# Interleaving the hidden-state and memory sums of squares with the final layer norm of the first block

A Trainium2 kernel in raw Bass, reviewed for correctness before it was run.

## The reference

~~~python
import math
import jax, jax.numpy as jnp
from jax import lax
import numpy as np
D_MODEL = 1024
BATCH = 1
SEQ = 512
DEPTH = 2
N_A_LAYERS = DEPTH // 2
N_B_LAYERS = DEPTH - N_A_LAYERS
HG_HEADS = 8
HG_DIM = D_MODEL // HG_HEADS
HG_CHUNK = 32
SW_Q_HEADS = 16
SW_KV_HEADS = 4
SW_HEAD_DIM = D_MODEL // SW_Q_HEADS
SW_GROUP = SW_Q_HEADS // SW_KV_HEADS
SW_WINDOW = 128
REL_BUCKETS = 32
REL_MAX_DIST = 128
FFN_DIM = 2816
CONV_WIDTH = 3
ALPHA = (2.0 * DEPTH) ** 0.25
BETA = (8.0 * DEPTH) ** -0.25
LN_EPS = 1e-5
RMS_EPS = 1e-6
def layer_norm(x, g, b):
    xf = x.astype(jnp.float32)
    mu = xf.mean(-1, keepdims=True)
    var = jnp.square(xf - mu).mean(-1, keepdims=True)
    y = (xf - mu) * lax.rsqrt(var + LN_EPS) * g.astype(jnp.float32) + b.astype(jnp.float32)
    return y.astype(x.dtype)
def hgrn2_chunkwise(q, k, v, log_f):
    B, S, H, Dk = q.shape
    Dv = v.shape[-1]
    n = S // HG_CHUNK
    def chunks(a):
        return a.reshape(B, n, HG_CHUNK, H, a.shape[-1]).transpose(1, 0, 3, 2, 4)
    qc, kc, vc = chunks(q), chunks(k), chunks(v)
    bc = jnp.cumsum(chunks(log_f), axis=3)
    causal = jnp.tril(jnp.ones((HG_CHUNK, HG_CHUNK), dtype=bool))[:, :, None]
    def step(state, inp):
        q_, k_, v_, b_ = inp
        o_inter = jnp.einsum('bhtk,bhkv->bhtv', q_ * jnp.exp(b_), state)
        diff = b_[:, :, :, None, :] - b_[:, :, None, :, :]
        decay = jnp.where(causal, jnp.exp(jnp.minimum(diff, 0.0)), 0.0)
        scores = jnp.einsum('bhtsk,bhsk->bhts', q_[:, :, :, None, :] * decay, k_)
        o = o_inter + jnp.einsum('bhts,bhsv->bhtv', scores, v_)
        b_last = b_[:, :, -1, :]
        k_dec = k_ * jnp.exp(b_last[:, :, None, :] - b_)
        state = jnp.exp(b_last)[..., None] * state + jnp.einsum('bhsk,bhsv->bhkv', k_dec, v_)
        return state, o
    state0 = jnp.zeros((B, H, Dk, Dv), jnp.float32)
    _, o = lax.scan(step, state0, (qc, kc, vc, bc))
    return o.transpose(1, 0, 3, 2, 4).reshape(B, S, H, Dv)
def hgrn2_mixer(h, w_in, lower_bound, g_norm_w, w_out):
    B, S, D = h.shape
    q, f, i, g = jnp.split(h @ w_in, 4, axis=-1)
    def heads(a):
        return a.reshape(B, S, HG_HEADS, HG_DIM).astype(jnp.float32)
    lb = lower_bound.astype(jnp.float32).reshape(HG_HEADS, HG_DIM)
    fg = lb + (1.0 - lb) * jax.nn.sigmoid(heads(f))
    o = hgrn2_chunkwise(jax.nn.silu(heads(q)), 1.0 - fg, heads(i), jnp.log(fg))
    o = o * lax.rsqrt(jnp.mean(jnp.square(o), -1, keepdims=True) + RMS_EPS)
    o = o * g_norm_w.astype(jnp.float32) * jax.nn.silu(heads(g))
    return o.reshape(B, S, D).astype(h.dtype) @ w_out
def t5_causal_bucket(dist):
    exact = REL_BUCKETS // 2
    d = jnp.maximum(dist, 1).astype(jnp.float32)
    log_b = exact + (jnp.log(d / exact) / math.log(REL_MAX_DIST / exact)
                     * (REL_BUCKETS - exact)).astype(jnp.int32)
    return jnp.where(dist < exact, dist, jnp.minimum(log_b, REL_BUCKETS - 1))
def banded_bias_and_mask(rel_table, n_blocks):
    t = jnp.arange(SW_WINDOW)[:, None] + SW_WINDOW
    s = jnp.arange(2 * SW_WINDOW)[None, :]
    dist = t - s
    bias = rel_table[t5_causal_bucket(jnp.maximum(dist, 0))].transpose(2, 0, 1)
    band = (dist >= 0) & (dist < SW_WINDOW)
    has_prev = (jnp.arange(n_blocks) > 0)[:, None, None]
    mask = band[None] & (has_prev | (s >= SW_WINDOW)[None])
    return bias, mask
def swa_sink_mixer(h, k, v, w_q, sinks, bias, mask, w_out):
    B, S, D = h.shape
    nb = S // SW_WINDOW
    q = (h @ w_q).reshape(B, nb, SW_WINDOW, SW_KV_HEADS, SW_GROUP, SW_HEAD_DIM)
    def with_prev(a):
        ab = a.reshape(B, nb, SW_WINDOW, SW_KV_HEADS, SW_HEAD_DIM)
        prev = jnp.pad(ab, ((0, 0), (1, 0), (0, 0), (0, 0), (0, 0)))[:, :-1]
        return jnp.concatenate([prev, ab], axis=2)
    kk, vv = with_prev(k), with_prev(v)
    scale = SW_HEAD_DIM ** -0.5
    logits = jnp.einsum('bntgrd,bnsgd->bngrts', q, kk).astype(jnp.float32) * scale
    logits = logits + bias.astype(jnp.float32).reshape(SW_KV_HEADS, SW_GROUP, SW_WINDOW, 2 * SW_WINDOW)
    logits = jnp.where(mask[None, :, None, None], logits, -jnp.inf)
    sink = sinks.astype(jnp.float32).reshape(1, 1, SW_KV_HEADS, SW_GROUP, 1)
    m = jnp.maximum(logits.max(-1), sink)
    p = jnp.exp(logits - m[..., None])
    denom = p.sum(-1) + jnp.exp(sink - m)
    o = jnp.einsum('bngrts,bnsgd->bntgrd', p, vv.astype(jnp.float32))
    o = o / jnp.moveaxis(denom, -1, 2)[..., None]
    return o.reshape(B, S, D).astype(h.dtype) @ w_out
def conv_ffn(h, w_in, conv_w, conv_b, w_out):
    u = h @ w_in
    C = u.shape[-1]
    u = lax.conv_general_dilated(u, conv_w[:, None, :], window_strides=(1,),
                                 padding=[(CONV_WIDTH - 1, 0)],
                                 dimension_numbers=('NWC', 'WIO', 'NWC'),
                                 feature_group_count=C) + conv_b
    a, b = jnp.split(u, 2, axis=-1)
    return (jax.nn.silu(a) * b) @ w_out
def first_inputs(seed: int = 0) -> dict:
    key = jax.random.key(seed)
    ks = jax.random.split(key, 24)
    D, F = D_MODEL, FFN_DIM
    kv_dim = SW_KV_HEADS * SW_HEAD_DIM
    nrm = jax.random.normal
    x = nrm(ks[0], (BATCH, SEQ, D), jnp.float32)
    hgrn_w_in = nrm(ks[1], (N_A_LAYERS, D, 4 * D), jnp.float32) * D ** -0.5
    hgrn_w_in = hgrn_w_in.at[..., 2 * D:3 * D].multiply(BETA)
    hgrn_lb_logits = nrm(ks[2], (N_A_LAYERS + 1, D), jnp.float32) * 0.5
    hgrn_gnorm_w = 1.0 + 0.02 * nrm(ks[3], (N_A_LAYERS, HG_DIM), jnp.float32)
    hgrn_w_out = nrm(ks[4], (N_A_LAYERS, D, D), jnp.float32) * D ** -0.5 * BETA
    swa_w_q = nrm(ks[5], (N_B_LAYERS, D, D), jnp.float32) * D ** -0.5
    swa_sinks = nrm(ks[6], (N_B_LAYERS, SW_Q_HEADS), jnp.float32) * 0.5
    swa_w_out = nrm(ks[7], (N_B_LAYERS, D, D), jnp.float32) * D ** -0.5 * BETA
    shared_w_kv = nrm(ks[8], (D, 2 * kv_dim), jnp.float32) * D ** -0.5
    shared_w_kv = shared_w_kv.at[:, kv_dim:].multiply(BETA)
    rel_bias = nrm(ks[9], (REL_BUCKETS, SW_Q_HEADS), jnp.float32) * 0.5
    ffn_w_in = nrm(ks[10], (DEPTH, D, 2 * F), jnp.float32) * D ** -0.5 * BETA
    ffn_conv_w = nrm(ks[11], (DEPTH, CONV_WIDTH, 2 * F), jnp.float32) * CONV_WIDTH ** -0.5
    ffn_conv_b = nrm(ks[12], (DEPTH, 2 * F), jnp.float32) * 0.02
    ffn_w_out = nrm(ks[13], (DEPTH, F, D), jnp.float32) * F ** -0.5 * BETA
    ln_mix_g = 1.0 + 0.02 * nrm(ks[14], (DEPTH, D), jnp.float32)
    ln_mix_b = 0.02 * nrm(ks[15], (DEPTH, D), jnp.float32)
    ln_ffn_g = 1.0 + 0.02 * nrm(ks[16], (DEPTH, D), jnp.float32)
    ln_ffn_b = 0.02 * nrm(ks[17], (DEPTH, D), jnp.float32)
    return {"x": x, "hgrn_w_in": hgrn_w_in, "hgrn_lb_logits": hgrn_lb_logits,
            "hgrn_gnorm_w": hgrn_gnorm_w, "hgrn_w_out": hgrn_w_out,
            "swa_w_q": swa_w_q, "swa_sinks": swa_sinks, "swa_w_out": swa_w_out,
            "shared_w_kv": shared_w_kv, "rel_bias": rel_bias,
            "ffn_w_in": ffn_w_in, "ffn_conv_w": ffn_conv_w, "ffn_conv_b": ffn_conv_b,
            "ffn_w_out": ffn_w_out, "ln_mix_g": ln_mix_g, "ln_mix_b": ln_mix_b,
            "ln_ffn_g": ln_ffn_g, "ln_ffn_b": ln_ffn_b}
def first_block(x, hgrn_w_in, hgrn_lb_logits, hgrn_gnorm_w, hgrn_w_out,
              swa_w_q, swa_sinks, swa_w_out, shared_w_kv, rel_bias,
              ffn_w_in, ffn_conv_w, ffn_conv_b, ffn_w_out,
              ln_mix_g, ln_mix_b, ln_ffn_g, ln_ffn_b):
    B, S, D = x.shape
    n_blocks = S // SW_WINDOW
    lower_bounds = jnp.cumsum(jax.nn.softmax(hgrn_lb_logits.astype(jnp.float32), axis=0), axis=0)
    bias, mask = banded_bias_and_mask(rel_bias, n_blocks)
    h = x
    k_shared = v_shared = None
    for layer in range(DEPTH):
        if layer < N_A_LAYERS:
            mix = hgrn2_mixer(h, hgrn_w_in[layer], lower_bounds[layer],
                              hgrn_gnorm_w[layer], hgrn_w_out[layer])
        else:
            j = layer - N_A_LAYERS
            mix = swa_sink_mixer(h, k_shared, v_shared, swa_w_q[j], swa_sinks[j],
                                 bias, mask, swa_w_out[j])
        h = layer_norm(ALPHA * h + mix, ln_mix_g[layer], ln_mix_b[layer])
        ff = conv_ffn(h, ffn_w_in[layer], ffn_conv_w[layer], ffn_conv_b[layer], ffn_w_out[layer])
        h = layer_norm(ALPHA * h + ff, ln_ffn_g[layer], ln_ffn_b[layer])
        if layer == N_A_LAYERS - 1:
            k_flat, v_flat = jnp.split(h @ shared_w_kv, 2, axis=-1)
            k_shared = k_flat.reshape(B, S, SW_KV_HEADS, SW_HEAD_DIM)
            v_shared = v_flat.reshape(B, S, SW_KV_HEADS, SW_HEAD_DIM)
    return h
DEPTH_2 = 1
HEAD_DIM = 64
MIX_WIDTH = D_MODEL
POOL_WIDTH = MIX_WIDTH // 4
POOL_GROUPS = 4
POOL_GROUP_DIM = POOL_WIDTH // POOL_GROUPS
POOL_WINDOWS = (2, 4, 8, 16)
FOX_WIDTH = MIX_WIDTH // 2
FOX_HEADS = FOX_WIDTH // HEAD_DIM
MEM_HEADS = 4
MEM_WIDTH = MEM_HEADS * HEAD_DIM
N_MEM = 256
Q_BLOCK = 128
EPS = 1e-6
SPLIT_SIZES = (POOL_WIDTH, POOL_WIDTH, FOX_WIDTH, FOX_WIDTH, FOX_WIDTH, FOX_HEADS, FOX_WIDTH, MEM_WIDTH, MEM_WIDTH)
IN_WIDTH = sum(SPLIT_SIZES)
def rms_norm(x, g):
    xf = x.astype(jnp.float32)
    y = xf * lax.rsqrt(jnp.mean(xf * xf, axis=-1, keepdims=True) + EPS)
    return (y * g.astype(jnp.float32)).astype(x.dtype)
def split_cols(proj):
    parts, off = [], 0
    for w in SPLIT_SIZES:
        parts.append(proj[..., off:off + w])
        off += w
    return parts
def to_heads(t, n_heads):
    b, s, _ = t.shape
    return t.reshape(b, s, n_heads, HEAD_DIM).transpose(0, 2, 1, 3)
def from_heads(t):
    b, h, s, d = t.shape
    return t.transpose(0, 2, 1, 3).reshape(b, s, h * d)
def pool_mixer(u, w_pool, scale):
    b, s, _ = u.shape
    uf = u.reshape(b, s, POOL_GROUPS, POOL_GROUP_DIM).astype(jnp.float32)
    csum = jnp.cumsum(uf, axis=1)
    pos = jnp.arange(1, s + 1, dtype=jnp.float32)
    pooled = []
    for g, w in enumerate(POOL_WINDOWS):
        cg = csum[:, :, g]
        lag = jnp.pad(cg, ((0, 0), (w, 0), (0, 0)))[:, :s]
        count = jnp.minimum(pos, float(w))
        pooled.append((cg - lag) / count[None, :, None])
    pooled = jnp.stack(pooled, axis=2)
    d = (pooled - uf).astype(u.dtype)
    y = jnp.einsum('bsgc,gce->bsge', d, w_pool).reshape(b, s, POOL_WIDTH)
    return y * scale
def fox_attention(q, k, v, logf):
    b, h, s, dh = q.shape
    n_blocks = s // Q_BLOCK
    F = jnp.cumsum(logf.astype(jnp.float32), axis=-1)
    qb = q.reshape(b, h, n_blocks, Q_BLOCK, dh).transpose(2, 0, 1, 3, 4)
    Fb = F.reshape(b, h, n_blocks, Q_BLOCK).transpose(2, 0, 1, 3)
    pos_k = jnp.arange(s)
    scale = 1.0 / math.sqrt(dh)
    def block(args):
        qi, Fi, i = args
        logits = jnp.einsum('bhqd,bhkd->bhqk', qi, k).astype(jnp.float32) * scale
        logits = logits + Fi[..., None] - F[:, :, None, :]
        pos_q = i * Q_BLOCK + jnp.arange(Q_BLOCK)
        causal = pos_k[None, :] <= pos_q[:, None]
        logits = jnp.where(causal, logits, -1e30)
        p = jax.nn.softmax(logits, axis=-1)
        return jnp.einsum('bhqk,bhkd->bhqd', p.astype(v.dtype), v)
    out = lax.map(block, (qb, Fb, jnp.arange(n_blocks)))
    return out.transpose(1, 2, 0, 3, 4).reshape(b, h, s, dh)
def memory_attention(q, k, v):
    scale = 1.0 / math.sqrt(q.shape[-1])
    logits = jnp.einsum('bhqd,bhmd->bhqm', q, k).astype(jnp.float32) * scale
    p = jax.nn.softmax(logits, axis=-1)
    return jnp.einsum('bhqm,bhmd->bhqd', p.astype(v.dtype), v)
def second_inputs(seed: int = 0) -> dict:
    key = jax.random.key(seed)
    ks = jax.random.split(key, 16)
    f32 = jnp.float32
    x = jax.random.normal(ks[0], (BATCH, SEQ, D_MODEL), f32)
    mem = jax.random.normal(ks[1], (BATCH, N_MEM, D_MODEL), f32)
    norm_g = 1.0 + 0.02 * jax.random.normal(ks[2], (DEPTH_2, D_MODEL), f32)
    w_in = jax.random.normal(ks[3], (DEPTH_2, D_MODEL, IN_WIDTH), f32) * D_MODEL ** -0.5
    b_f = 1.0 + 4.0 * jax.random.uniform(ks[4], (DEPTH_2, FOX_HEADS), f32)
    w_pool = jax.random.normal(ks[5], (DEPTH_2, POOL_GROUPS, POOL_GROUP_DIM, POOL_GROUP_DIM), f32) * POOL_GROUP_DIM ** -0.5
    pool_scale = 1.0 + 0.02 * jax.random.normal(ks[6], (DEPTH_2, POOL_WIDTH), f32)
    fox_q_g = 1.0 + 0.02 * jax.random.normal(ks[7], (DEPTH_2, HEAD_DIM), f32)
    fox_k_g = 1.0 + 0.02 * jax.random.normal(ks[8], (DEPTH_2, HEAD_DIM), f32)
    mem_norm_g = 1.0 + 0.02 * jax.random.normal(ks[9], (DEPTH_2, D_MODEL), f32)
    w_mem_kv = jax.random.normal(ks[10], (DEPTH_2, D_MODEL, 2 * MEM_WIDTH), f32) * D_MODEL ** -0.5
    mem_q_g = 1.0 + 0.02 * jax.random.normal(ks[11], (DEPTH_2, HEAD_DIM), f32)
    mem_k_g = 1.0 + 0.02 * jax.random.normal(ks[12], (DEPTH_2, HEAD_DIM), f32)
    w_out = jax.random.normal(ks[13], (DEPTH_2, MIX_WIDTH, D_MODEL), f32) * MIX_WIDTH ** -0.5
    return {"x": x, "mem": mem, "norm_g": norm_g, "w_in": w_in, "b_f": b_f,
            "w_pool": w_pool, "pool_scale": pool_scale, "fox_q_g": fox_q_g,
            "fox_k_g": fox_k_g, "mem_norm_g": mem_norm_g, "w_mem_kv": w_mem_kv,
            "mem_q_g": mem_q_g, "mem_k_g": mem_k_g, "w_out": w_out}
def second_block(x, mem, norm_g, w_in, b_f, w_pool, pool_scale, fox_q_g, fox_k_g,
              mem_norm_g, w_mem_kv, mem_q_g, mem_k_g, w_out):
    for l in range(DEPTH_2):
        h = rms_norm(x, norm_g[l])
        proj = jnp.einsum('bsd,de->bse', h, w_in[l])
        u_a, g_a, q_b, k_b, v_b, f_b, g_b, q_m, g_m = split_cols(proj)
        y_a = pool_mixer(u_a, w_pool[l], pool_scale[l])
        q = rms_norm(to_heads(q_b, FOX_HEADS), fox_q_g[l])
        k = rms_norm(to_heads(k_b, FOX_HEADS), fox_k_g[l])
        v = to_heads(v_b, FOX_HEADS)
        logf = jax.nn.log_sigmoid((f_b + b_f[l]).astype(jnp.float32)).transpose(0, 2, 1)
        y_b = from_heads(fox_attention(q, k, v, logf))
        mem_n = rms_norm(mem, mem_norm_g[l])
        kv = jnp.einsum('bmd,de->bme', mem_n, w_mem_kv[l])
        k_m = rms_norm(to_heads(kv[..., :MEM_WIDTH], MEM_HEADS), mem_k_g[l])
        v_m = to_heads(kv[..., MEM_WIDTH:], MEM_HEADS)
        q_mh = rms_norm(to_heads(q_m, MEM_HEADS), mem_q_g[l])
        y_m = from_heads(memory_attention(q_mh, k_m, v_m))
        mixed = jnp.concatenate([y_a * jax.nn.silu(g_a),
                                 y_b * jax.nn.silu(g_b),
                                 y_m * jax.nn.silu(g_m)], axis=-1)
        x = x + jnp.einsum('bse,ed->bsd', mixed, w_out[l])
    return x
def setup_inputs(seed=0):
    out = dict(first_inputs(seed))
    for name, value in second_inputs(seed + 1).items():
        if name != "x":
            out[name + "_2"] = value
    return out
def reference(
    x, hgrn_w_in, hgrn_lb_logits, hgrn_gnorm_w, hgrn_w_out, swa_w_q, swa_sinks, swa_w_out,
    shared_w_kv, rel_bias, ffn_w_in, ffn_conv_w, ffn_conv_b, ffn_w_out, ln_mix_g, ln_mix_b,
    ln_ffn_g, ln_ffn_b, mem_2, norm_g_2, w_in_2, b_f_2, w_pool_2, pool_scale_2, fox_q_g_2,
    fox_k_g_2, mem_norm_g_2, w_mem_kv_2, mem_q_g_2, mem_k_g_2, w_out_2,
):
    x = first_block(
        x, hgrn_w_in, hgrn_lb_logits, hgrn_gnorm_w, hgrn_w_out, swa_w_q, swa_sinks, swa_w_out,
        shared_w_kv, rel_bias, ffn_w_in, ffn_conv_w, ffn_conv_b, ffn_w_out, ln_mix_g, ln_mix_b,
        ln_ffn_g, ln_ffn_b,
    )
    return second_block(
        x, mem_2, norm_g_2, w_in_2, b_f_2, w_pool_2, pool_scale_2, fox_q_g_2, fox_k_g_2,
        mem_norm_g_2, w_mem_kv_2, mem_q_g_2, mem_k_g_2, w_out_2,
    )
_drawn_inputs = setup_inputs
def setup_inputs(seed=0):
    import zlib
    import numpy as np
    out = dict(_drawn_inputs(seed))
    spreads = {}
    factors = {'hgrn_lb_logits': 4.292,
     'hgrn_gnorm_w': 8.0,
     'swa_sinks': 8.0,
     'rel_bias': 4.137,
     'ffn_conv_b': 8.0,
     'norm_g_2': 6.59,
     'pool_scale_2': 8.0,
     'fox_q_g_2': 8.0,
     'fox_k_g_2': 8.0,
     'mem_norm_g_2': 8.0,
     'mem_q_g_2': 8.0,
     'mem_k_g_2': 8.0}
    for name, (base, spread) in spreads.items():
        noise = np.random.default_rng([zlib.crc32(name.encode()), seed]).standard_normal(out[name].shape)
        drawn = base * np.exp(spread * noise) if base else spread * noise
        out[name] = __import__('jax').numpy.asarray(drawn.astype(out[name].dtype))
    for name, factor in factors.items():
        out[name] = (out[name] * factor).astype(out[name].dtype)
    return out
~~~

## The kernel before

This version passed the check below.

Parts that the change does not touch are left out, as marked.

~~~python
from contextlib import ExitStack
import numpy as np
import concourse.bass as bass
from concourse import mybir
F32 = mybir.dt.float32
F32R = mybir.dt.float32r
U32 = mybir.dt.uint32
ALU = mybir.AluOpType
ACT = mybir.ActivationFunctionType
AX_X = mybir.AxisListType.X
P = 128
D = 1024
KB = D // P
T = 512
TT = T // P
FFN = 2816
FB = FFN // P
DEPTH = 2
HEADS = 8
LEVELS = 7
SWH = 16
MEM = 256
ALPHA = (2.0 * DEPTH) ** 0.25
LN_EPS = 1e-5
RMS_EPS = 1e-6
NEG = -1e30
TINY = 2.0 ** -64
SCALE = 64 ** -0.5
BUCKETS = 32
POOL_WINDOWS = (2, 4, 8, 16)
N_HG = 0
N_HO = N_HG + 16
N_F0 = N_HO + 4
N_D0 = N_F0 + FB
N_KV = N_D0 + FB // 2
N_SQ = N_KV + 2
N_SO = N_SQ + 4
N_F1 = N_SO + 4
N_D1 = N_F1 + FB
N_MEM = N_D1 + FB // 2
N_FG = N_MEM + 2
N_UA = N_FG + 1
N_QM = N_UA + 1
N_GA = N_QM + 1
N_GM = N_GA + 1
N_FX = N_GM + 1
N_OUT = N_FX + 8
N_ALL = N_OUT + 4
PARAMS = [("lb", 16), ("gnorm", 1), ("conv_w", 264), ("conv_b", 88), ("mix_g", 16), ("mix_b", 16),
          ("ffn_g", 16), ("ffn_b", 16), ("norm_g", 8), ("mem_g", 8), ("pool_scale", 2),
          ("fox_qg", 1), ("fox_kg", 1), ("mem_qg", 1), ("mem_kg", 1), ("forget_b", 1)]
CONSTS = [("ident", P), ("mean", P), ("mean64", P), ("causal", P), ("carry", T), ("eps_ln", 1),
          ("eps_rms", 1), ("one", 1), ("inv_count", 2 * T)]
def columns(table):
    at, out = 0, {}
    for name, n in table:
        out[name] = (at, at + n)
        at += n
    return out, at
PCOL, NPAR = columns(PARAMS)
CCOL, NCON = columns(CONSTS)
def build(nc, stream, x_t, mem_t, params, consts, masks, sinks, rel_in, w_pool, out):
    bias_rows = nc.dram_tensor("bias_rows", (P, SWH, 2 * P), F32).ap()
    forget_rows = nc.dram_tensor("forget_rows", (8, T), F32).ap()
# ... lines 65 to 67 left out
    with ExitStack() as ctx:
        def sb(name, shape, dt=F32, scope=ctx):
            return scope.enter_context(nc.sbuf_tensor(name, shape, dt))
        def sem(name):
            return ctx.enter_context(nc.semaphore(name))
        H = sb("H", [P, KB, T])
        with ExitStack() as s:
            PL2 = sb("PL2", [P, 3, 2, T], F32, s)
            PT2 = sb("PT2", [P, 2, 2, T], F32, s)
            TO = sb("TO", [P, T], F32, s)
        AH = sb("AH", [P, KB, T], F32R)
        AL = sb("AL", [P, KB, T], F32R)
        RAW = [sb(f"RAW{s}", [P, 2048]) for s in range(2)]
        WH = [sb(f"WH{s}", [P, 2048], F32R) for s in range(2)]
        WL = [sb(f"WL{s}", [P, 2048], F32R) for s in range(2)]
        PAR = sb("PAR", [P, NPAR])
        CON = sb("CON", [P, NCON])
        MASK = sb("MASK", [P, 8, P])
        SINK = sb("SINK", [P, SWH])
        LB = sb("LB", [P, 4, 8])
        SMALL = sb("SMALL", [P, 4, 3, 4])
        PAD = sb("PAD", [P, 1])
        par = {k: PAR[:, a:b] for k, (a, b) in PCOL.items()}
        con = {k: CON[:, a:b] for k, (a, b) in CCOL.items()}
        CONVW = par["conv_w"].rearrange("p (l t a j) -> p l t a j", l=2, t=3, a=2)
        CONVB = par["conv_b"].rearrange("p (l a j) -> p l a j", l=2, a=2)
        NMAX, SUMS, SNK, RDEN = (SMALL[:, i] for i in range(4))
        with ExitStack() as s:
            sb("OH_HEAD", [P, 2, T], F32, s)
            SQH = sb("SQH", [P, 2, T], F32, s)
            RH = sb("RH", [P, 2, T], F32, s)
            PU = sb("PU", [P, 2, T], F32, s)
            sb("OL_HEAD", [P, 2, T], F32, s)
            PS = sb("PS", [P, 2, T], F32, s)
            PD = sb("PD", [P, 2, T], F32, s)
            TP = sb("TP", [P, T], F32, s)
            WP = sb("WP", [P, 2, P], F32, s)
        with ExitStack() as s:
            OH = sb("OH", [P, KB, T], F32R, s)
            OL = sb("OL", [P, KB, T], F32R, s)
            with ExitStack() as s1:
                one = lambda name: sb(name, [P, 2, T], F32, s1)
                E1, E2, KK, BB, EB, QQ, QI, KD = (one(n) for n in ("E1", "E2", "KK", "BB", "EB", "QQ", "QI", "KD"))
                DD = sb("DD", [P, 2, 2, T], F32, s1)
                QT = sb("QT", [P, 2, 2, T], F32, s1)
                KT_ = sb("KT_", [P, 2, 2, T], F32, s1)
                SS = sb("SS", [P, 2, TT, P], F32, s1)
                VV = sb("VV", [P, TT, 2 * P], F32, s1)
            with ExitStack() as s1:
                REL = sb("REL", [BUCKETS, SWH + 2 * P], F32, s1)
                ROWS = sb("ROWS", [SWH, 2 * P], F32, s1)
                ROWM = sb("ROWM", [SWH, 2 * P], F32, s1)
            with ExitStack() as s1:
                BIAS = sb("BIAS", [P, SWH, 2 * P], F32, s1)
                KT = sb("KT", [P, 2, T], F32, s1)
                VT = sb("VT", [P, TT, 2 * P], F32, s1)
                KC = sb("KC", [P, T], F32, s1)
                VC = sb("VC", [P, TT, P], F32, s1)
                QB = sb("QB", [P, 4, T], F32, s1)
                PL = sb("PL", [P, 3, 4, 2 * P], F32, s1)
                PT = sb("PT", [P, 2, 8, P], F32, s1)
            with ExitStack() as s1:
                MT = sb("MT", [P, KB, MEM], F32, s1)
                MH = sb("MH", [P, KB, MEM], F32R, s1)
                ML = sb("ML", [P, KB, MEM], F32R, s1)
                TN = sb("TN", [P, KB, T], F32, s1)
            with ExitStack() as s1:
                FBC = sb("FBC", [P, 8, T], F32, s1)
                KM = sb("KM", [P, 2, MEM], F32, s1)
                VM = sb("VM", [P, 2, MEM], F32, s1)
                QKN = sb("QKN", [P, 4, 2, T], F32, s1)
                VF = sb("VF", [P, 4, TT, P], F32, s1)
                SG = sb("SG", [P, KB, T], F32, s1)
                QMN = sb("QMN", [P, 2, T], F32, s1)
                FG_ = SG[0:8, 2:6]
        with ExitStack() as s:
            GH = sb("GH", [P, FB, T], F32R, s)
            GL = sb("GL", [P, FB, T], F32R, s)
            with ExitStack() as s1:
                CA = sb("CA", [P, 2, T], F32, s1)
                CB = sb("CB", [P, 2, T], F32, s1)
            with ExitStack() as s1:
                MEAN = sb("MEAN", [P, T], F32, s1)
                VAR = sb("VAR", [P, T], F32, s1)
        with ExitStack() as s:
            sb("BEHIND", [P, 48 * 256], F32, s)
            SQ = sb("SQ", [P, 4, T], F32, s)
            SY = sb("SY", [P, T], F32, s)
            SY2 = sb("SY2", [P, T], F32, s)
        bank = [ctx.enter_context(nc.psum_tensor(f"pair{i}", [P, 2, T], F32)) for i in range(4)]
        def bk(i):
            return bank[i // 2][:, i % 2]
        w_loaded = [sem("w_loaded0"), sem("w_loaded1")]
        w_hi, w_lo, w_used = sem("w_hi"), sem("w_lo"), sem("w_used")
        consts_in, rel_loaded, mem_loaded = sem("consts_in"), sem("rel_loaded"), sem("mem_loaded")
        x_loaded = [sem("x_loaded0"), sem("x_loaded1")]
        a_ready, ah_ready, o_ready, g_ready = sem("a_ready"), sem("ah_ready"), sem("o_ready"), sem("g_ready")
# ... lines 165 to 178 left out
        y_added, y2_added = sem("y_added"), sem("y2_added")
        h_ready, h_squared, h_summed, h_rstd, t_made = (sem(n) for n in ("h_ready", "h_squared", "h_summed", "h_rstd", "t_made"))
        m_squared, m_summed, m_rstd, tm_made = (sem(n) for n in ("m_squared", "m_summed", "m_rstd", "tm_made"))
        u_read, a_silu = sem("u_read"), sem("a_silu")
        kv_copied, qb_copied, group_copied = sem("kv_copied"), sem("qb_copied"), sem("group_copied")
# ... lines 184 to 191 left out
        def wcols(slot):
            return (WH[slot][:, :].rearrange("p (k c) -> p k c", k=8), WL[slot][:, :].rearrange("p (k c) -> p k c", k=8))
        def wrows(slot):
            return (WH[slot][:, :].rearrange("p (k c) -> p k c", k=2), WL[slot][:, :].rearrange("p (k c) -> p k c", k=2))
        def halves(ap, m):
            return ap.rearrange("p h (n w m) -> p (h n) w m", w=2, m=m)
        SW_UNITS = [("sw", b, (2 * h, 2 * h + 1)) for b in range(4) for h in range(2)]
        LAST_UNITS = [("fox", j, (n,)) for j in range(4) for n in range(TT)] + \
                     [("mem", 4 + b, (2 * h, 2 * h + 1)) for b in range(2) for h in range(2)]
        U_LAST = 2 * len(SW_UNITS)
        def rows_of(unit, buf, slot):
            kind, _, tiles = unit
            if kind == "fox":
                return buf[:, slot, :, 0:(tiles[0] + 1) * P]
            if kind == "mem":
                return buf[:, slot].rearrange("p x (t s) -> p x t s", t=2)
            return buf[:, slot].rearrange("p (x t) s -> p x t s", t=2)
        def per_row(unit, small, slot):
            if unit[0] == "fox":
                return small[:, slot, 0:2]
            return small[:, slot].rearrange("p (x t) -> p x t", t=2)
        def ends_pair(units, i):
            return i >= 0 and (i + 1 == len(units) or units[i + 1][1] != units[i][1])
        block = ctx.enter_context(nc.Block())
        @block.sync
# ... lines 217 to 241 left out
        def _(pe):
            def three(out_, wh, wl, xh, xl, start, stop):
                pe.matmul(out_, wh, xh, start=start, stop=False)
                pe.matmul(out_, wh, xl, start=False, stop=False)
                return pe.matmul(out_, wl, xh, start=False, stop=stop)
            def col_chunk(n, slot, banks, xh, xl, ms=(0, 1), ready=None, w=T, last=True, mid=None, ks=range(KB)):
                if ks[0] == 0:
# ... lines 249 to 286 left out
            def layer_sums(idx):
                def add(b, what, start=False, stop=False):
                    return pe.matmul(bk(b), con["mean"], what, start=start, stop=stop)
                pe.wait_ge(y_added, idx + 1)
                add(0, SY[:, :], start=True)
# ... lines 292 to 295 left out
                pe.wait_ge(y_squared, 8 * idx + 6)
                add(1, SQ[:, 1])
                pe.wait_ge(y_ready, 8 * idx + 8)
                add(0, H[:, 7], stop=True).then_inc(y_summed, 1)
                pe.wait_ge(y_squared, 8 * idx + 7)
                add(1, SQ[:, 2])
                pe.wait_ge(y_squared, 8 * idx + 8)
                add(1, SQ[:, 3], stop=True).then_inc(y_summed, 1)
            def early_projection(n0, j, ready, count):
                pe.wait_ge(ready, count)
# ... lines 306 to 312 left out
            def project_f(it, first=False):
                if not first:
                    pe.wait_ge(v_copied, it)
                col_chunk(N_HG + 4 * it, 0, (bk(0), bk(1)), AH, AL, ready=(a_ready, 0) if first else None)
            def hgrn(it, last):
# ... lines 318 to 343 left out
                for h in range(2):
                    for c in range(TT - 1):
                        mm = pe.transpose(bk(4 + h)[:, c * P:c * P + P], KD[:, h, c * P:c * P + P], con["ident"])
                mm.then_inc(kd_turned, 1)
                if not last:
                    project_f(it + 1)
                pe.wait_ge(kd_copied, it + 1)
# ... lines 351 to 365 left out
                def sums():
                    pe.wait_ge(o_squared, it + 1)
                    for h in range(2):
                        mm = pe.matmul(bk(6 + h), con["mean"], DD[:, 0, h], start=True, stop=True)
                    mm.then_inc(o_summed, 1)
                if last:
# ... lines 372 to 418 left out
            def attend(u0, units, query, key, value, PL, PT, pair_free, early=None):
                def keys_of(unit, n):
                    return {"sw": (max(n - 1, 0), min(n + 1, 2)), "fox": (0, n + 1), "mem": (0, 2)}[unit[0]]
                def score(i):
                    kind, b, tiles = units[i]
# ... lines 424 to 436 left out
                def turn(i):
# ... lines 438 to 442 left out
                    for t in range(len(tiles)):
                        for x in range(2):
                            src = rows[:, x] if kind == "fox" else rows[:, x, t]
                            for kb in range(tiles[0] + 1 if kind == "fox" else 2):
                                at = x * 4 + 2 * t + kb
                                mm = pe.transpose(bk(4 + at // 4)[:, at % 4 * P:at % 4 * P + P],
                                                  src[:, kb * P:kb * P + P], con["ident"])
                    mm.then_inc(p_turned, 1)
                def weigh(i):
# ... lines 452 to 470 left out
                        early(0)
                    turn(i)
                    if i:
                        weigh(i - 1)
                if early:
                    early(1)
                weigh(len(units) - 1)
            s0 = N_KV % 2
            col_chunk(N_KV, s0, (bk(2), bk(3)), AH, AL, ready=(a_ready, 16))
            tok_chunk(N_KV + 1, 1 - s0, [bk(4 + t // 2)[:, 256 * (t % 2):256 * (t % 2) + 256] for t in range(TT)], 0, 256, AH, AL)
            pe.wait_ge(kv_copied, 2)
            s0 = N_SQ % 2
            with pe.Fori(0, 2) as it:
                col_chunk(N_SQ + 2 * it, s0, (bk(0), bk(1)), AH, AL)
                col_chunk(N_SQ + 2 * it + 1, 1 - s0, (bk(2), bk(3)), AH, AL)
                pe.wait_ge(qb_copied, 2 * it + 2)
                pe.wait_ge(group_copied, it + 1)
                pe.wait_ge(o_ready, 8 + 4 * it)
                attend(8 * it, SW_UNITS,
                       lambda b, n: QB[:, b, n * P:n * P + P],
                       lambda b, k0, nk: KC[:, k0 * P:(k0 + nk) * P],
                       lambda b, t, x: VC[:, t, 64 * x:64 * x + 64], PL, PT, 8 + 4 * it)
            for j in range(2):
                early_projection(N_SO, j, o_ready, 10 + 2 * j)
            out_projection(N_SO, 16)
            layer_sums(2)
            ffn(1, N_F1, N_D1, 24)
            layer_sums(3)
            for m in range(KB):
                pe.wait_ge(h_squared, m + 1)
                pe.matmul(bk(2), con["mean"], SQ[:, m % 2], start=m == 0, stop=m == 7).then_inc(h_summed, 1)
            for m in range(KB):
                pe.wait_ge(m_squared, m + 1)
                pe.matmul(bk(3)[:, 0:MEM], con["mean"], TN[:, m, 0:MEM], start=m == 0, stop=m == 7).then_inc(m_summed, 1)
            s0 = N_MEM % 2
            col_chunk(N_MEM, s0, (bk(4), bk(5)), MH, ML, ready=(m_ready, 0), w=MEM)
            tok_chunk(N_MEM + 1, 1 - s0, [bk(6)[:, 256 * t:256 * t + 256] for t in range(2)], 0, 256, MH, ML)
            pe.wait_ge(n_squared, 1)
            pe.matmul(bk(7).rearrange("p (t c) -> p t c", t=2), con["mean64"], SQH[:, :, 0:MEM], start=True, stop=True).then_inc(n_summed, 1)
            col_chunk(N_FG, N_FG % 2, (bk(1),), AH, AL, ms=(0,), ready=(a_ready, 32))
            def head_norm(i):
                pe.wait_ge(n_squared, i + 1)
                for x in range(2):
                    mm = pe.matmul(bk(4 + x), con["mean64"], SQH[:, x], start=True, stop=True)
                mm.then_inc(n_summed, 1)
            pe.wait_ge(z_abs, 1)
            pe.wait_ge(n_made, 1)
            col_chunk(N_UA, N_UA % 2, (bk(0), bk(1)), AH, AL)
            col_chunk(N_QM, N_QM % 2, (bk(2), bk(3)), AH, AL)
            pe.wait_ge(pu_read, 1)
            col_chunk(N_GA, N_GA % 2, (bk(0), bk(1)), AH, AL, mid=lambda: head_norm(1))
            pe.wait_ge(pool_w_loaded, 16)
            pe.wait_ge(pooled, 1)
            pe.wait_ge(vm_copied, 1)
            for b in range(2):
                mm = pe.matmul(bk(6 + b), WP[:, b], PD[:, b], start=True, stop=True)
            mm.then_inc(pool_mm, 1)
            pe.wait_ge(n_made, 2)
            col_chunk(N_GM, N_GM % 2, (bk(2), bk(3)), AH, AL)
            s0 = N_FX % 2
            with pe.Fori(0, 4) as j:
                pe.wait_ge(n_made, j + 2)
# ... lines 533 to 550 left out
        def _(act):
            def split_hi(n, slot, uses):
                if not (isinstance(n, int) and n >= N_ALL):
                    if not (isinstance(n, int) and n < 2):
                        act.wait_ge(w_used, n - 1)
                    act.wait_ge(w_loaded[slot], 16 * uses)
# ... lines 557 to 577 left out
            def rstd(out_, in_, scale, eps):
                act.activation(out_, in_, ACT.Ln, bias=eps, scale=scale)
                act.drain()
                return act.activation(out_, out_, ACT.Exp, scale=-0.5)
            def softplus(out_, z, done):
                act.activation(out_, z, ACT.Abs)
                act.drain()
                act.activation(out_, out_, ACT.Exp, scale=-1.0)
                act.drain()
                act.activation(out_, out_, ACT.Ln, bias=con["one"]).then_inc(done, 1)
            def exp_of(ap, done):
                act.activation(ap, ap, ACT.Exp).then_inc(done, 1)
# ... lines 590 to 610 left out
            def hgrn(it, last):
                for lv in range(1, LEVELS):
                    act.wait_ge(level_shifted, 7 * it + lv + 1)
                    act.activation(DD[:, lv % 2], DD[:, lv % 2], ACT.Exp).then_inc(level_exp, 1)
                    if lv == 5:
                        split_loop(N_HG + 2, 4, it)
                        act.activation(VV[:, :, :].rearrange("p (a b) c -> p a (b c)", a=2), bank[0][:, :, :], ACT.Copy).then_inc(v_copied, 1)
                act.wait_ge(kd_turned, it + 1)
                act.activation(QT[:, 0, :, 0:3 * P], bank[2][:, :, 0:3 * P], ACT.Copy).then_inc(kd_copied, 1)
                act.wait_ge(w_used, N_HG + 4 + 4 * it)
                softplus(E2[:, :, :], bank[1][:, :, :], gate_soft)
                split_loop(N_HG + 3, 4, it)
                act.wait_ge(gate_logsig, it + 1)
                exp_of(E2[:, :, :], gate_sig)
                if not last:
                    front_f(it + 1)
                act.wait_ge(o_mm, it + 1)
                act.activation(DD[:, 0], bank[2][:, :, :], ACT.Square).then_inc(o_squared, 1)
                if not last:
                    decays(it + 1)
                act.drain()
                act.wait_ge(o_summed, it + 1)
                rstd(DD[:, 1], bank[3][:, :, :], float(D // P), con["eps_rms"]).then_inc(o_rstd, 1)
                if not last:
                    front_q(it + 1)
            front_f(0)
            decays(0)
            front_q(0)
            with act.Fori(0, 3) as it:
                act.preload_act_table_set("natural_log_exp_and_others")
                hgrn(it, False)
            act.preload_act_table_set("natural_log_exp_and_others")
            hgrn(3, True)
            def layer_norm(idx, g, b, split, n_last, load=None):
                for m in range(KB):
                    act.wait_ge(y_ready, 8 * idx + m + 1)
                    if m >= 4:
                        act.wait_ge(y2_added, 5 * idx + m - 3)
                    act.activation(SQ[:, m % 4], H[:, m], ACT.Square).then_inc(y_squared, 1)
                split_next(n_last)
                if load:
                    load()
                act.wait_ge(var_made, idx + 1)
                rstd(VAR[:, :], VAR[:, :], 1.0, con["eps_ln"]).then_inc(rstd_made, 1)
                for m in range(KB):
                    act.wait_ge(normed, 8 * idx + m + 1)
                    ins = act.activation(H[:, m], H[:, m], ACT.Identity, bias=b[:, m:m + 1], scale=g[:, m:m + 1])
                    if split:
                        act.drain()
                        act.activation(AH[:, m], H[:, m], ACT.Copy).then_inc(ah_ready, 1)
                    else:
                        ins.then_inc(h_ready, 1)
            def ffn(n_in, n_down, layer):
                with act.Fori(0, FB // 2) as j:
                    act.preload_act_table_set("silu_and_others")
                    split_loop(n_in, 2, j)
                    act.wait_ge(u_read, FB * layer + 2 * j + 1)
                    act.activation(CB[:, :, :], CA[:, :, :], ACT.Silu).then_inc(a_silu, 1)
                    split_loop(n_in + 1, 2, j)
                split_next(n_down)
                with act.Fori(0, 4) as j:
                    act.preload_act_table_set("natural_log_exp_and_others")
                    split_loop(n_down + 1, 2, j)
                    split_loop(n_down + 2, 2, j)
                split_next(n_down + 9)
            act.preload_act_table_set("natural_log_exp_and_others")
            for j in range(3):
                split_next(N_HO + j)
            layer_norm(0, par["mix_g"][:, 0:8], par["mix_b"][:, 0:8], True, N_HO + 3)
            ffn(N_F0, N_D0, 0)
            act.preload_act_table_set("natural_log_exp_and_others")
            def load_bias():
                act.dma_start(BIAS[:, :, :], bias_toeplitz).then_inc(bias_loaded, 16)
            layer_norm(1, par["ffn_g"][:, 0:8], par["ffn_b"][:, 0:8], True, N_D0 + 10, load_bias)
            def attend(u0, units, PL, PT):
                def expo(i):
                    kind, _, tiles = units[i]
                    act.drain()
                    act.wait_ge(l_ready, u0 + i + 1)
                    s = i % 3
                    if kind == "sw":
                        act.activation(SNK[:, s], SNK[:, s], ACT.Exp)
                    rows = rows_of(units[i], PL, s)
# ... lines 694 to 696 left out
                    ins.then_inc(p_exp, 1)
                expo(0)
                for i, (kind, _, tiles) in enumerate(units):
                    if i + 1 < len(units):
                        expo(i + 1)
                    act.wait_ge(p_turned, u0 + i + 1)
                    if i >= 2:
                        act.wait_ge(pv_mm, u0 + i - 1)
                    w = (tiles[0] + 1) * P if kind == "fox" else T
                    act.activation(PT[:, i % 2, :, 0:w], bank[2][:, :, 0:w], ACT.Copy).then_inc(pt_ready, 1)
            split_next(N_KV)
            act.activation(KT[:, :, :], bank[1][:, :, :], ACT.Copy).then_inc(kv_copied, 1)
            split_next(N_KV + 1)
            act.activation(VT[:, :, :].rearrange("p (a b) c -> p a (b c)", a=2), bank[2][:, :, :], ACT.Copy).then_inc(kv_copied, 1)
            with act.Fori(0, 2) as it:
                act.preload_act_table_set("natural_log_exp_and_others")
                for h in range(2):
                    split_loop(N_SQ + h, 2, it)
                    act.activation(QB[:, 2 * h:2 * h + 2], bank[h][:, :, :], ACT.Copy).then_inc(qb_copied, 1)
                attend(8 * it, SW_UNITS, PL, PT[:, :, :, :].rearrange("p s (x k) c -> p s x (k c)", x=2))
            act.preload_act_table_set("natural_log_exp_and_others")
            for j in range(3):
                split_next(N_SO + j)
            layer_norm(2, par["mix_g"][:, 8:16], par["mix_b"][:, 8:16], True, N_SO + 3)
            ffn(N_F1, N_D1, 1)
            act.preload_act_table_set("natural_log_exp_and_others")
            def load_memory():
                act.dma_start(MT[:, :, :], mem_t).then_inc(mem_loaded, 16)
                act.dma_start(WP[:, :, :], w_pool).then_inc(pool_w_loaded, 16)
            layer_norm(3, par["ffn_g"][:, 8:16], par["ffn_b"][:, 8:16], False, N_D1 + 10, load_memory)
            for m in range(KB):
                act.wait_ge(h_ready, m + 1)
                if m >= 2:
                    act.wait_ge(h_summed, m - 1)
                act.activation(SQ[:, m % 2], H[:, m], ACT.Square).then_inc(h_squared, 1)
            act.wait_ge(mem_loaded, 16)
            for m in range(KB):
                act.activation(TN[:, m, 0:MEM], MT[:, m], ACT.Square).then_inc(m_squared, 1)
            act.wait_ge(h_summed, 8)
            act.drain()
            rstd(VAR[:, :], bk(2), 1.0, con["eps_rms"]).then_inc(h_rstd, 1)
            act.wait_ge(m_summed, 8)
            act.drain()
            rstd(MEAN[:, 0:MEM], bk(3)[:, 0:MEM], 1.0, con["eps_rms"]).then_inc(m_rstd, 1)
            for m in range(KB):
                act.wait_ge(tm_made, m + 1)
                act.activation(MH[:, m], MT[:, m], ACT.Copy).then_inc(mh_ready, 1)
            for m in range(KB):
                act.wait_ge(t_made, m + 1)
                act.activation(AH[:, m], TN[:, m], ACT.Copy).then_inc(ah_ready, 1)
            def head_rstd(i, in_, w):
                act.drain()
                act.wait_ge(n_summed, i + 1)
                rstd(RH[:, :, 0:w], in_, 1.0, con["eps_rms"]).then_inc(n_rstd, 1)
            split_next(N_MEM)
            act.activation(SQH[:, :, 0:MEM], bank[2][:, :, 0:MEM], ACT.Square).then_inc(n_squared, 1)
            split_next(N_MEM + 1)
            act.activation(VM[:, :, :], bk(6).rearrange("p (t c) -> p t c", t=2), ACT.Copy).then_inc(vm_copied, 1)
            head_rstd(0, bk(7).rearrange("p (t c) -> p t c", t=2), MEM)
            split_next(N_FG)
            act.wait_ge(z_abs, 1)
            act.activation(FG_[:, 1], FG_[:, 1], ACT.Exp, scale=-1.0)
            act.drain()
            act.activation(FG_[:, 1], FG_[:, 1], ACT.Ln, bias=con["one"][0:8]).then_inc(z_exp, 1)
            act.wait_ge(f_made, 1)
            act.dma_start(forget_rows, FG_[:, 3]).then_inc(f_stored, 16)
            split_next(N_UA)
            act.wait_ge(w_used, N_QM + 1)
            act.activation(SQH[:, :, :], bank[1][:, :, :], ACT.Square).then_inc(n_squared, 1)
            split_next(N_QM)
            head_rstd(1, bank[2][:, :, :], T)
# ... lines 768 to 775 left out
            with act.Fori(0, 4) as j:
                act.preload_act_table_set("natural_log_exp_and_others")
                act.wait_ge(w_used, N_FX + 1 + 2 * j)
                act.activation(SQH[:, :, :], bank[0][:, :, :], ACT.Square).then_inc(n_squared, 1)
                split_loop(N_FX, 2, j)
                head_rstd(j + 2, bank[2][:, :, :], T)
# ... lines 782 to 795 left out
        def _(dve):
# ... lines 797 to 826 left out
            def front_f(it, later):
# ... lines 828 to 840 left out
                for h in range(2):
                    ins = dve.tensor_tensor_scan(BB[:, h], con["carry"], EB[:, h], 0.0, ALU.mult, ALU.add)
                ins.then_inc(b_made, 1)
                dve.drain()
# ... lines 845 to 860 left out
            def hgrn(it, last):
# ... lines 862 to 904 left out
                ins.then_inc(state_made, 1)
                if not last:
                    dve.drain()
                    front_f(it + 1, True)
# ... lines 909 to 919 left out
                dve.drain()
                if not last:
                    front_q(it + 1)
                    dve.drain()
# ... lines 924 to 928 left out
            hgrn(3, True)
            def layer_norm(idx, n_last, split):
                for m in range(KB):
                    if m < 7:
# ... lines 933 to 936 left out
                    if 1 <= m <= 5:
# ... lines 938 to 942 left out
                        if m == 1:
                            dve.tensor_copy(SY2[:, :], SQ[:, 0]).then_inc(y2_added, 1)
                        else:
                            dve.tensor_tensor(SY2[:, :], SY2[:, :], SQ[:, (m - 1) % 4], ALU.add).then_inc(y2_added, 1)
                dve.drain()
                dve.wait_ge(y_summed, 2 * idx + 1)
# ... lines 949 to 964 left out
                for m in range(KB):
                    dve.drain()
                    dve.tensor_tensor(H[:, m], H[:, m], VAR[:, :], ALU.mult).then_inc(normed, 1)
                    if m + 2 < KB:
                        centre(m + 2)
                    if split and m >= 2:
                        low(m - 2)
                if split:
                    low(6)
                    low(7)
            def ffn(layer, n_in):
                def conv(out_, src, ab, j):
# ... lines 977 to 980 left out
                    for d in (1, 2):
                        dve.drain()
                        for c in range(2):
                            blk = bass.ds(2 * j + c, 1)
                            ins = dve.scalar_tensor_tensor(out_[:, c, d:T], src[:, c, 0:T - d], CONVW[:, layer, 2 - d, ab, blk],
                                                           out_[:, c, d:T], ALU.mult, ALU.add)
                    return ins
                with dve.Fori(0, FB // 2) as j:
                    dve.drain()
# ... lines 990 to 1005 left out
            def attend(u0, units, PL, first_stage, finish, sink):
                def logits(i):
# ... lines 1008 to 1018 left out
                    ins = dve.tensor_reduce(nmax, rows, AX_X, ALU.max, negate=True)
                    if sink is not None:
                        dve.drain()
                        of_rows = sink(u[1]).unsqueeze(2).broadcast_to([P, 2, 2])
# ... lines 1023 to 1032 left out
                for i, u in enumerate(units):
# ... lines 1034 to 1037 left out
                    dve.wait_ge(p_exp, u0 + i + 1)
                    if sink is not None:
                        dve.tensor_tensor(SUMS[:, s], SUMS[:, s], SNK[:, s], ALU.add)
                        dve.drain()
# ... lines 1042 to 1077 left out
            for m in range(KB):
                dve.scalar_tensor_tensor(MT[:, m], MT[:, m], par["mem_g"][:, m:m + 1], MEAN[:, 0:MEM],
                                         ALU.mult, ALU.mult).then_inc(tm_made, 1)
            for m in range(KB):
                dve.wait_ge(mh_ready, m + 1)
                dve.tensor_tensor(ML[:, m], MT[:, m], MH[:, m].bitcast(F32), ALU.subtract).then_inc(m_ready, 1)
            dve.wait_ge(h_rstd, 1)
            for m in range(KB + 2):
                if m < KB:
                    dve.scalar_tensor_tensor(TN[:, m], H[:, m], par["norm_g"][:, m:m + 1], VAR[:, :],
                                             ALU.mult, ALU.mult).then_inc(t_made, 1)
                if m >= 2:
                    dve.wait_ge(ah_ready, 24 + m - 1)
                    dve.tensor_tensor(AL[:, m - 2], TN[:, m - 2], AH[:, m - 2].bitcast(F32), ALU.subtract).then_inc(a_ready, 1)
            def head_norm(i, src, gains, out_, w):
                dve.wait_ge(n_rstd, i + 1)
                for x in range(2):
                    ins = dve.scalar_tensor_tensor(out_[:, x, 0:w], src[:, x, 0:w], gains[x], RH[:, x, 0:w], ALU.mult, ALU.mult)
                ins.then_inc(n_made, 1)
            head_norm(0, bank[2], (par["mem_kg"], par["mem_kg"]), KM, MEM)
            dve.wait_ge(w_used, N_FG + 1)
            dve.tensor_scalar(FG_[:, 0], bk(1)[0:8], par["forget_b"][0:8], None, ALU.add)
# ... lines 1100 to 1105 left out
            dve.drain()
            dve.tensor_tensor_scan(FG_[:, 3], con["one"][0:8].broadcast_to([8, T]), FG_[:, 2], 0.0, ALU.mult, ALU.add).then_inc(f_made, 1)
            dve.wait_ge(w_used, N_UA + 1)
            dve.tensor_copy(PU[:, :, :], bank[0][:, :, :]).then_inc(pu_read, 1)
# ... lines 1110 to 1124 left out
            dve.drain()
            inv = con["inv_count"].rearrange("p (b t) -> p b t", b=2)
            dve.tensor_tensor(PD[:, :, :], PD[:, :, :], inv, ALU.mult)
            dve.drain()
# ... lines 1129 to 1141 left out
            def last_logits(u, src, dst):
                kind, b, tiles = u
                if kind == "mem":
                    dve.tensor_scalar(dst, src, SCALE, None, ALU.mult)
                    return
                w = (tiles[0] + 1) * P
                dve.scalar_tensor_tensor(dst, src, SCALE, FBC[:, 2 * b:2 * b + 2, 0:w], ALU.mult, ALU.subtract)
                dve.drain()
                diag = dst[:, :, w - P:w]
                dve.tensor_tensor(diag, diag, con["causal"].unsqueeze(1).broadcast_to([P, 2, P]), ALU.add)
            def gated(b):
                dve.tensor_tensor(TO[:, :], bk(6 + b % 2), SG[:, 2 + b], ALU.mult)
# ... lines 1154 to 1167 left out
def col_chunks(w, cols):
    out = []
    for parts in cols:
# ... lines 1171 to 1173 left out
        out.append(c.reshape(8, P, 256).transpose(1, 0, 2).reshape(1, P, 2048))
    return out
def row_chunks(w):
    n = w.shape[0] // 256
    return [w.reshape(n, 2, P, 1024).transpose(0, 2, 1, 3).reshape(n, P, 2048)]
def per_feature(a):
    n = a.shape[-1] // P
    return np.moveaxis(a.reshape(*a.shape[:-1], n, P), -1, 0).reshape(P, -1)
def constants():
    c = np.zeros((P, NCON), np.float32)
# ... lines 1184 to 1187 left out
    put("ident", np.eye(P))
    put("mean", 1.0 / D)
    put("mean64", (i[:, None] // 64 == i[None, :] // 64) / 64.0)
    put("causal", np.where(i[None, :] <= i[:, None], 0.0, NEG))
# ... lines 1192 to 1210 left out
    hot = ((bucket[None] == np.arange(BUCKETS)[:, None]) & ok[None]).astype(np.float32)
    return c, masks, hot, np.where(ok, 0.0, NEG).astype(np.float32)
def kernel(**inputs):
    import concourse.bacc as bacc
    from concourse.bass_utils import run_bass_kernel_spmd
    a = {k: np.asarray(v) for k, v in inputs.items()}
    con, masks, hot, row_mask = constants()
    parts = []
    w = a["hgrn_w_in"][0]
# ... lines 1220 to 1244 left out
    def twice(v):
        return np.concatenate([v, v]).reshape(P, 1)
    vec = {
        "lb": per_feature(a["hgrn_lb_logits"]), "gnorm": a["hgrn_gnorm_w"].reshape(P, 1),
# ... lines 1249 to 1266 left out
    arrays = {
        "stream": stream,
        "x_t": a["x"][0].reshape(T, KB, P).transpose(2, 1, 0),
        "mem_t": a["mem_2"][0].reshape(MEM, KB, P).transpose(2, 1, 0),
        "params": params, "consts": con, "masks": masks, "sinks": a["swa_sinks"].reshape(SWH),
        "rel_in": rel_in, "w_pool": w_pool,
# ... lines 1273 to 1275 left out
    args = [nc.dram_tensor(k, v.shape, mybir.dt.from_np(v.dtype), kind="ExternalInput").ap() for k, v in arrays.items()]
    out = nc.dram_tensor("out", (P, KB, T), F32, kind="ExternalOutput").ap()
# ... lines 1278 to 1282 left out
~~~

## The change

The RMS statistics that open the second block used to begin only after the last layer norm had finished all eight feature blocks. The change moves the squaring of H and of the memory tokens into that layer norm's scaling loop on the Activation engine, one block behind the scaling. The tensor engine then accumulates the two sums alternately, in banks 2 and 3. All four SQ slots are used instead of two, so the squares can run further ahead of the matmuls.

~~~diff
--- before.py
+++ after.py
@@ -497,10 +497,9 @@
             ffn(1, N_F1, N_D1, 24)
             layer_sums(3)
             for m in range(KB):
                 pe.wait_ge(h_squared, m + 1)
-                pe.matmul(bk(2), con["mean"], SQ[:, m % 2], start=m == 0, stop=m == 7).then_inc(h_summed, 1)
-            for m in range(KB):
+                pe.matmul(bk(2), con["mean"], SQ[:, m % 4], start=m == 0, stop=m == 7).then_inc(h_summed, 1)
                 pe.wait_ge(m_squared, m + 1)
                 pe.matmul(bk(3)[:, 0:MEM], con["mean"], TN[:, m, 0:MEM], start=m == 0, stop=m == 7).then_inc(m_summed, 1)
             s0 = N_MEM % 2
             col_chunk(N_MEM, s0, (bk(4), bk(5)), MH, ML, ready=(m_ready, 0), w=MEM)
@@ -640,8 +639,17 @@
                 act.preload_act_table_set("natural_log_exp_and_others")
                 hgrn(it, False)
             act.preload_act_table_set("natural_log_exp_and_others")
             hgrn(3, True)
+            def squares(m):
+                if m < 0:
+                    act.wait_ge(mem_loaded, 16)
+                    return
+                act.wait_ge(h_ready, m + 1)
+                if m >= 4:
+                    act.wait_ge(h_summed, m - 3)
+                act.activation(SQ[:, m % 4], H[:, m], ACT.Square).then_inc(h_squared, 1)
+                act.activation(TN[:, m, 0:MEM], MT[:, m], ACT.Square).then_inc(m_squared, 1)
             def layer_norm(idx, g, b, split, n_last, load=None):
                 for m in range(KB):
                     act.wait_ge(y_ready, 8 * idx + m + 1)
                     if m >= 4:
@@ -659,8 +667,11 @@
                         act.drain()
                         act.activation(AH[:, m], H[:, m], ACT.Copy).then_inc(ah_ready, 1)
                     else:
                         ins.then_inc(h_ready, 1)
+                        squares(m - 1)
+                if not split:
+                    squares(KB - 1)
             def ffn(n_in, n_down, layer):
                 with act.Fori(0, FB // 2) as j:
                     act.preload_act_table_set("silu_and_others")
                     split_loop(n_in, 2, j)
@@ -723,16 +734,8 @@
             def load_memory():
                 act.dma_start(MT[:, :, :], mem_t).then_inc(mem_loaded, 16)
                 act.dma_start(WP[:, :, :], w_pool).then_inc(pool_w_loaded, 16)
             layer_norm(3, par["ffn_g"][:, 8:16], par["ffn_b"][:, 8:16], False, N_D1 + 10, load_memory)
-            for m in range(KB):
-                act.wait_ge(h_ready, m + 1)
-                if m >= 2:
-                    act.wait_ge(h_summed, m - 1)
-                act.activation(SQ[:, m % 2], H[:, m], ACT.Square).then_inc(h_squared, 1)
-            act.wait_ge(mem_loaded, 16)
-            for m in range(KB):
-                act.activation(TN[:, m, 0:MEM], MT[:, m], ACT.Square).then_inc(m_squared, 1)
             act.wait_ge(h_summed, 8)
             act.drain()
             rstd(VAR[:, :], bk(2), 1.0, con["eps_rms"]).then_inc(h_rstd, 1)
             act.wait_ge(m_summed, 8)
~~~

## The check

The check is the build for the chip, then a run in the instruction-level simulator with its race detector on. The run must end, and the outputs must be finite and agree with the reference within bounds. The ways it can end:

A. it passes
B. a data race: two accesses to the same memory (SBUF, PSUM or DRAM) that nothing orders, a PSUM bank conflict among them
C. a semaphore race: a wait that different increments can meet, or an increment or clear that is not ordered with a wait and can change what the wait sees
D. deadlock or hang: instructions wait on each other for ever, whether the build finds the cycle, the simulator stops, or the run times out
E. NaN or inf turns up in an output or on the way
F. wrong values: finite, but they differ from the reference by more than the check allows
G. a read of memory that was never written or still holds another tile's data, or an access out of bounds
H. the build refuses the kernel: no space, an operand or instruction that the hardware rules do not allow, or a check of the builder such as low-precision accumulation
I. the chip stops the program with an error

## The review, before the run

**SQ slots.** ACT writes `SQ[:, m % 4]` and PE reads `SQ[:, m % 4]`, so the indices agree. Block m overwrites the slot of block m-4. The matmul of block m-4 makes `h_summed` equal m-3, which is what `act.wait_ge(h_summed, m - 3)` asks for.

The first four writes have no `h_summed` wait, so the layer norm's own readers of SQ must be finished.
- PE reads slots 1, 2 and 3 last; the final read carries `add(1, SQ[:, 3], stop=True).then_inc(y_summed, 1)`.
- DVE needs that increment before it reads bank 1 for the variance. It then gives `var_made`, and later `normed`.
- ACT issues `squares(0)` after `normed` 8·3+2, so the chain covers all four slots.
- DVE's reads of SQ into SY2 precede its own `dve.drain()` and `var_made`.

**Aliases in SBUF.** Offsets are from the common scope base.
- SQ lies behind 48 KiB, at 48–56K. SY is at 56–58K and SY2 at 58–60K.
- MT is at 32–40K, MH at 40–48K, ML at 48–56K and TN at 56–72K.
- `TN[:, 0]` therefore sits on SY and `TN[:, 1]` on SY2, and TN is now written inside the layer norm. This is the place that deserves the least trust.
- PE reads SY and SY2 before the `y_summed` increments, so `var_made` and `normed` order those reads ahead of ACT. The hidden DVE statistics lines could use SY as scratch only before `var_made`. The visible loop afterwards touches H and VAR, plus `centre`.
- The rest of TN covers GL, whose readers are the down-projection matmuls, finished before `y_ready`. MEAN and VAR lie at 88–92K, clear of TN.
- ML covers SQ. DVE writes ML after `mh_ready`, downstream of `m_rstd`, and ACT has passed both `h_summed` 8 and `m_summed` 8 by then.

**H.** The scaling of `H[:, m]` increments `h_ready`, and `squares(m)` waits for m+1 before it reads. DVE's `centre(m + 2)` and its multiply work on later blocks; ACT takes each block only after `normed`.

**MT and TN.** `squares(-1)`, called at m = 0, waits for `mem_loaded` 16, and the DMA was issued earlier in the same function by `load_memory`. DVE overwrites MT and TN only after `m_rstd` and `h_rstd`, so after every square and every matmul.

**Counts.** The loop calls squares(-1) to squares(6), and `squares(KB - 1)` follows. That gives eight increments each of `h_squared` and `m_squared`, against PE waits of 1 to 8. PE gives eight each of `h_summed` and `m_summed`, matching the two waits for 8. Each semaphore has one incrementing engine. Only layer norm 3 has `split` false, so `h_ready` and these counters start at zero.

**Deadlock.** PE now alternates h0, m0, h1, m1 and so on. ACT at block 4 waits for h0, which needs only `h_squared` 1. At block 7 it waits for h3, which needs PE past m2; ACT squared that memory block long before. DVE's unsplit loop does not wait for these squares, so nothing closes a cycle.

**PSUM.** Banks 2 and 3 held down-projection results. DVE has read all of them by `y_ready` 32, ahead of `normed` and `h_squared` 1. The Trainium skill's PSUM page says a starting matmul clears written bits over its own 2 KiB bank only, so two open groups in banks 2 and 3 do not disturb each other. ACT reads bank 2 after `h_summed` 8 while PE may still write bank 3; these are different banks. The layer-norm statistics use banks 0 and 1.

**VAR and MEAN reuse.** VAR is overwritten after `h_summed` 8, which implies `normed` 32. MEAN is overwritten after `m_summed` 8, and its last `centre` came earlier.

**Numerics and build.** The operands, summation order and shapes in each group are unchanged. Square and Identity already ran under the same table set. `squares` is defined before its use, and nothing new is allocated.

Chances: A 94%, B 3%, C 0.5%, D 1%, E 0.3%, F 0.6%, G 0.3%, H 0.2%, I 0.1%.

Forecast: A.

## The result

The version passed the check.

## Which parts matter

Each of these was run through the same check:

- the change without its part at lines 501 to 502 (from `pe.matmul(bk(2), con["mean"], SQ[:, m % 2], start=m == 0, stop=m == 7)`) of the kernel before: failed with a data race ("RaceCondition: Single-core race (core 0) / WRITE(SQ) without proper synchronization with prior op READ(SQ) which is PE instruction #5552, but this WRITE is only synchronized with PE instructions through #5550. / Prior Instruction I-2917 :  PE Matmult wait:S[h_squared]>=3 out=[dt.float32@pair1_set:[[1024, 128], [1, 512]]] in=[dt.float32@SQ_set:[[2048, 128], [1, 512]], dt.float32@CON_set+128:[[2051, 128], [1, 128]]] start_tensor_calc=False stop_tensor_calc=False tile_size=(128, 128) tile_position=(0, 0)  update:S[h_summed]++1")
- the change without its part at lines 727 to 734 (from `for m in range(KB):`) of the kernel before: failed with a data race ("RaceCondition: Single-core race (core 0) / WRITE(SQ) without proper synchronization with prior op READ(SQ) which is PE instruction #5558, but this WRITE is only synchronized with PE instructions through #5556. / Prior Instruction I-2929 :  PE Matmult wait:S[h_squared]>=5 out=[dt.float32@pair1_set:[[1024, 128], [1, 512]]] in=[dt.float32@SQ_set:[[2048, 128], [1, 512]], dt.float32@CON_set+128:[[2051, 128], [1, 128]]] start_tensor_calc=False stop_tensor_calc=False tile_size=(128, 128) tile_position=(0, 0)  update:S[h_summed]++1")

## Why

**SQ slot reuse decides it.** ACT writes `SQ[:, m % 4]`, and PE reads the same index. From block 4 on, ACT runs `act.wait_ge(h_summed, m - 3)` before it overwrites a slot. The slot's previous occupant is block m-4, and its matmul raises `h_summed` to m-3. Only PE increments that semaphore, in program order, so the wait covers exactly the read that must be over.

The first run with a part left out put back PE's `SQ[:, m % 2]` and its two separate loops. The reported read waits `S[h_squared]>=3`, which is block 2, and with index 2 % 2 it reads slot 0. ACT next writes slot 0 at block 4, having waited only for `h_summed` 1, the matmul of block 0. The report matches: the write is "only synchronized with PE instructions through #5550", while the read is #5552, two matmuls later in that unbroken loop. PE would also read block 0's or block 4's slot for block 2, so by the code the values would be wrong as well; the check reported the race.

**The old loops had to go.** The second run kept the former ACT loops behind the new squares. The reported read waits `S[h_squared]>=5`, which is block 4 in slot 0. ACT's strongest wait by then comes from `squares(7)`, which asks for `h_summed` 4 and so covers block 3's matmul. The old loop's first write, to slot 0 at m = 0, has no `h_summed` wait. In the alternating PE order, block 3 and block 4 are two instructions apart, as #5556 and #5558 are.

**The first four SQ writes** have no `h_summed` wait. They rest on the layer norm's chain: `squares(0)` runs on the trip m = 1, after `act.wait_ge(normed, 8 * idx + m + 1)`. Behind that stand `rstd_made`, `var_made` and the second `y_summed` increment, which PE raises on its last SQ read. Some DVE lines of this chain are left out; the pass supports it, but no run isolates it.

**No cycle.** PE's order is h0, m0, h1, m1 and so on. ACT's order is hidden square m, then memory square m. In ACT's order, square m waits for PE's hidden matmul m-4, which stands behind memory matmul m-5. ACT posted that block's `m_squared` well before. A small slip would deadlock: suppose all of ACT's memory squares stayed behind its hidden squares. ACT would then wait at block 5 for `h_summed` 2, while PE stood at m0, ahead of h1, waiting for `m_squared` 1, which ACT posts only later (not run).

**Own-engine order on H.** `squares(m)` reads `H[:, m]` after `act.wait_ge(h_ready, m + 1)`, which the scaling itself raises. Calling it one block late, as `squares(m - 1)`, puts the next block's scaling between that increment and the wait. `mem_loaded` is waited for once at m = 0, before any MT read.

**Two open sums.** `bk(2)` and `bk(3)` are separate 2 KiB banks of one pair. The Trainium skill's page "PSUM — Partial Sum Buffer" says a starting matmul clears written bits only in its own bank. Were two such sums open in one bank, the second start would clear the first sum's bits (not run); here the hidden sum's 512 columns fill bank 2 by themselves.

**TN over SY and SY2.** `TN[:, 0]` and `TN[:, 1]` lie on those buffers, and the writes now come inside the layer norm. PE's read of SY precedes `y_summed`, hence `normed`. Its read of SY2 is in lines left out; it must open the bank 1 sum, since the printed adds to that bank have no start, so it comes before `y_summed` too. This place has no run of its own.

Nothing shown says whether the change made the kernel faster.

## On a chip

The pass as printed gives no times, and no chip run is shown. ACT may read bank 2 while PE still writes bank 3; the skill's PSUM page reports accesses to different banks as clean on trn2. The new squares use functions and a preloaded table set that the kernel before already used at this point, so by the code they add no new table demand.

## The review in hindsight

The forecast was right. The step that decided it was the count "The matmul of block m-4 makes `h_summed` equal m-3, which is what `act.wait_ge(h_summed, m - 3)` asks for", together with the check that both engines index SQ modulo 4. Both failing runs break exactly that pairing: one by PE's index, the other by writes to SQ that do not wait for `h_summed`.

The deadlock paragraph was also worked with actual blocks: "At block 7 it waits for h3, which needs PE past m2" holds.

One weakness is that the first-four-writes argument states as fact that DVE waits for the last `y_summed` increment before `var_made`. Only the wait for `2 * idx + 1` is printed, so that link was an inference. The review named the TN alias as least trusted; no run shown isolates it, whereas the SQ ring is where both runs with a part left out failed.

## What to carry to other kernels

When a buffer ring changes depth, recompute three things together: the writer's index, the reader's index and the count in the reuse wait, for a concrete block. A leftover index or loop of the old depth can leave a write unordered with a read, as both runs with a part left out showed. When work moves earlier, remove the old copy, and check which waits the first write to each slot relies on, and which other buffers share the memory that is now written earlier.
